# A change to a kernel

A Trainium2 kernel in raw Bass. Each change is traced through the code before it is run; then its result is given, and at the end why.

## The inputs

From the reference program:

~~~python
D_MODEL = 2048
BATCH = 1
SEQ = 256
DEPTH = 1
MIX_WIDTH = D_MODEL
DIFF_WIDTH = MIX_WIDTH // 2
MLA_WIDTH = MIX_WIDTH - DIFF_WIDTH
DH_DIFF = 64
DV_DIFF = 2 * DH_DIFF
H_DIFF = DIFF_WIDTH // DV_DIFF
QK_NOPE = 128
QK_ROPE = 64
QK_HEAD = QK_NOPE + QK_ROPE
V_MLA = 128
H_MLA = MLA_WIDTH // V_MLA
Q_LORA = 512
KV_LORA = 256
ROPE_THETA = 10000.0
D_FF = ((8 * D_MODEL + 3 * 256 - 1) // (3 * 256)) * 256
REL_BUCKETS = 32
REL_MAX_DIST = 128
Q_BLOCK = 128
EPS = 1e-6
Q_DIFF_COLS = H_DIFF * 2 * DH_DIFF
K_DIFF_COLS = H_DIFF * 2 * DH_DIFF
V_DIFF_COLS = H_DIFF * DV_DIFF
IN_COLS = Q_DIFF_COLS + K_DIFF_COLS + V_DIFF_COLS + Q_LORA + KV_LORA + QK_ROPE
MIX_WIDTH_2 = D_MODEL
GROUP_WIDTH = MIX_WIDTH_2 // 4
HEAD_DIM = 128
N_HEADS_PER_MIXER = GROUP_WIDTH // HEAD_DIM
CHUNK = 128
SHORT_CONV = 3
CONFORMER_CONV = 31
POOL_WINDOWS = (2, 4, 8, 16)
POOL_GROUP = GROUP_WIDTH // len(POOL_WINDOWS)
D_FF_2 = ((8 * D_MODEL // 3 + 255) // 256) * 256
PLE_DIM = 256
def setup_inputs(seed=0):
    out = dict(first_inputs(seed))
    for name, value in second_inputs(seed + 1).items():
        if name != "x":
            out[name + "_2"] = value
    return out
def setup_inputs(seed=0):
    import zlib
    import numpy as np
    out = dict(_drawn_inputs(seed))
    spreads = {}
    factors = {'g_norm1': 8.0,
     'g_q_diff': 8.0,
     'g_k_diff': 8.0,
     'lambda_vecs': 8.0,
     'g_subln': 24.021,
     'g_q_a': 8.0,
     'g_kv_a': 8.0,
     'g_q_mla': 8.0,
     'g_k_mla': 8.0,
     'g_norm2': 7.48,
     'sgu_ln_g_2': 49.6,
     'sgu_ln_b_2': 200.0,
     'sgu_b_2': 37.192,
     'cf_conv_b_2': 86.373,
     'cf_ln_g_2': 200.0,
     'cf_ln_b_2': 200.0,
     'norm_ple_g_2': 200.0,
     'norm_mix_g_2': 5.242,
     'pool_w_2': 3.689,
     'pool_scale_2': 8.0,
     'norm_ffn_g_2': 8.0,
     'p_2': 8.0,
     'w_ple_gate_2': 8.0,
     'w_ple_proj_2': 8.0}
    for name, (base, spread) in spreads.items():
        noise = np.random.default_rng([zlib.crc32(name.encode()), seed]).standard_normal(out[name].shape)
        drawn = base * np.exp(spread * noise) if base else spread * noise
        out[name] = __import__('jax').numpy.asarray(drawn.astype(out[name].dtype))
    for name, factor in factors.items():
        out[name] = (out[name] * factor).astype(out[name].dtype)
    return out
~~~

## The kernel

This version passes the check below. Parts that the changes do not touch are left out, as marked.

~~~python
import math
from contextlib import ExitStack
import concourse.bass as bass
import numpy as np
from concourse import mybir
F32 = mybir.dt.float32
F32R = mybir.dt.float32r
I32 = mybir.dt.int32
ALU = mybir.AluOpType
ACT = mybir.ActivationFunctionType
AX = mybir.AxisListType
P = 128
S = 256
TT = S // P
D = 2048
KT = D // P
NW = 512
PK = 2
UP = KT // PK
DFF = 5632
FFN_STEPS = DFF // NW
RAW, SPLIT = 6, 3
HEADS = 8
DH = 64
NOPE, ROPE, QK = 128, 64, 192
VW = 128
# ... lines 27 to 31 left out
ADA_GROUPS = tuple((0, 2, e) for e in range(EIGHTHS)) + ((3, 5, 1), (3, 5, 0), (2, 3, None))
ADA_FIRST = (0, 4, 8, 12, 16, 20, 24, 28, 32, 48, 64, 80)
ADA_PIECES = ADA_FIRST[-1]
ADA_BANK = 7
G_SHIFT2, G_GATE = 8, 10
FOLD_BEHIND = (26, 29, 32, 35, 38, 41, 44, 47, 51, 54, 56, 59, 61, 64, 67, 69)
FOLDED = range(ADA_FIRST[G_SHIFT2], ADA_FIRST[G_GATE], 2)
# ... lines 39 to 45 stand in the diff
GELU_C = math.sqrt(2.0 / math.pi)
CONF_TAPS, SHORT_TAPS = 31, 3
# ... lines 48 to 69 left out
def stages():
    sizes = (("in1", 8 * UP), ("q_b", 3 * 2), ("kv_b", 4), ("out1", 4 * UP),
             ("ffn1", FFN_STEPS * (2 * UP + 4 * 2)), ("in2", 8 * UP), ("out2", 4 * UP),
             ("ffn2", FFN_STEPS * (2 * UP + 4 * 2)), ("ple_g", 4 * UP))
# ... lines 74 to 76 left out
        n += size
    return first, n
# ... lines 79 to 85 stand in the diff
CONVENTIONAL = [(part, j) for part in (1, 0) for j in range(2 * GROUPS, UP)]
STEP_ORDER = (("b11", 0), ("c", 0), ("v", 0), ("b22", 0), ("c", 1), ("u", 0), ("c", 2), ("b21", 0), ("w", 0), ("z", 0), ("c", 3),
# ... lines 88 to 107 left out
    return next((FIRST[name] for name in ("ffn1", "ffn2") if FIRST[name] <= p < FIRST[name] + FFN_PIECES), None)
# ... lines 109 to 139 left out
LATE, LATE_TILES = 1, 4
MIX_TILES = [4 * g + k for g in MIX_ORDER for k in range(4)]
OUT2_PIECES = [(u, j) for first, end in ((0, 4), (4, 6), (6, 8)) for u in (0, 1) for j in range(first, end)] + \
    [(u, j) for u in (2, 3) for j in range(UP)]
OUT2_ENDS = (14, 16, 24, 32)
# ... lines 145 to 154 stand in the diff
    with ExitStack() as ctx:
        def sem(name):
            return ctx.enter_context(nc.semaphore(name))
        base = 16512
        def at(name, kb, shape, dt=F32):
            return nc.alloc_sbuf_tensor_at(name, shape, dt, offset=base + int(kb * 1024))
        x = at("x", 0, [P, TT, D])
        y = at("y", 16, [P, TT, D])
        raw = at("raw", 32, [P, RAW, PK, NW])
        w_lo = at("w_lo", 32, [P, RAW, PK, NW], F32R)
        w_hi = at("w_hi", 56, [P, SPLIT, PK, NW], F32R)
        fm_hi = at("fm_hi", 68, [P, KT, S], F32R)
        fm_lo = at("fm_lo", 84, [P, KT, S], F32R)
        fm_t = at("fm_t", 84, [P, KT, S])
        gate = at("gate", 100, [P, D])
# ... lines 170 to 176 left out
        gsub = at("gsub", 110.5, [P, KT])
# ... lines 178 to 186 left out
        rstd = at("rstd", 111.25, [P, 64])
# ... lines 188 to 231 left out
        evac2 = at("evac2", 197, [P, TT, NW])
# ... lines 233 to 235 left out
        part = at("part", 16, [P, 2, 4, S])
# ... lines 237 to 245 left out
        bn = at("bn", 106, [P, 8, 6])
        mean_var = at("mean_var", 106.25, [P, 8, 2])
# ... lines 248 to 253 stand in the diff
        emb_raw = [at(f"emb_raw{u}", 146 + 4 * u if u < 2 else 122 + 4 * u, [P, PK, NW]) for u in range(4)]
        emb_w_lo = [at(f"emb_w_lo{u}", 146 + 4 * u if u < 2 else 122 + 4 * u, [P, PK, NW], F32R) for u in range(4)]
        emb_w_hi = [at(f"emb_w_hi{u}", 154 + 4 * u if u < 2 else 130 + 4 * u, [P, PK, NW], F32R) for u in range(4)]
# ... lines 257 to 259 left out
        w_hi_more = [at(f"w_hi_more{k}", kb, [P, PK, NW], F32R) for k, kb in enumerate((178, 182, 100))]
        sum_kb = ((16, 28), (20, 138), (24, 142), (130, 134))
        sum_raw = [at(f"sum_raw{k}", kb[0], [P, PK, NW]) for k, kb in enumerate(sum_kb)]
        sum_w_lo = [at(f"sum_w_lo{k}", kb[0], [P, PK, NW], F32R) for k, kb in enumerate(sum_kb)]
        sum_w_hi = [at(f"sum_w_hi{k}", kb[1], [P, PK, NW], F32R) for k, kb in enumerate(sum_kb)]
        mixed_tiles = [at(f"mixed_tiles{k}", (20, 24)[k], [P, 4, PK, P]) for k in range(GROUPS)]
# ... lines 266 to 278 left out
        ps = ctx.enter_context(nc.psum_tensor("ps", [P, 8, NW], F32))
# ... lines 280 to 282 left out
        ada_used, rows_ready, c_ready, ada_folded = sem("ada_used"), sem("rows_ready"), sem("c_ready"), sem("ada_folded")
# ... lines 284 to 289 left out
        gate2_landed = [sem(f"gate2_landed{i}") for i in range(GATE2_RING)]
# ... lines 291 to 298 left out
        heads_turned, heads_copied, logits_done = sem("heads_turned"), sem("heads_copied"), sem("logits_done")
        maxes, exps_done, mix_ready = sem("maxes"), sem("exps_done"), sem("mix_ready")
        mix_turned, mix_copied, pv_done, pv_read = sem("mix_turned"), sem("mix_copied"), sem("pv_done"), sem("pv_read")
# ... lines 302 to 306 left out
        y_ready, sub_ready, sub_squared = sem("y_ready"), sem("sub_ready"), sem("sub_squared")
# ... lines 308 to 314 left out
        part_ready, part_hi, part_lo = sem("part_ready"), sem("part_hi"), sem("part_lo")
        tap_done, emb_tanh = sem("tap_done"), sem("emb_tanh")
# ... lines 317 to 322 stand in the diff
        emb_w_landed = [sem("emb_w_landed0"), sem("emb_w_landed1")]
        emb_hi_ready, emb_lo_ready, emb_summed = sem("emb_hi_ready"), sem("emb_lo_ready"), sem("emb_summed")
        block = ctx.enter_context(nc.Block())
        def sp_block2(sp, piece):
            def units(name, view, order):
                for n, u in enumerate(order):
                    for j in range(UP):
# ... lines 330 to 337 left out
                        if name == "ple_g" and (n, j) == (1, 0):
                            sp.wait_ge(pieces_used, FIRST["ple_g"])
# ... lines 340 to 358 left out
        def sp_ffn(sp, piece, name, g_view, u_view, d_view, between=None):
# ... lines 360 to 364 left out
            with sp.Fori(0, FFN_STEPS - 1) as i:
                for m in range(24):
                    p = i * 24 + f + 16 + m
                    slot = (f + 16 + m) % RAW
                    if m < 16:
                        part, j = step_source(m)
# ... lines 371 to 384 left out
        def _(sp):
# ... lines 386 to 409 left out
            def ada(n):
                if n - ADA in FOLDED:
                    sp.wait_ge(ada_folded, FOLDED.index(n - ADA) + 1)
# ... lines 413 to 415 left out
            def gate2_load(k):
                if k < GATE2_RING:
                    sp.wait_ge(ada_used, ada_steps(ADA_PIECES - GATE2_RING + k + 1))
                else:
                    sp.wait_ge(gate2_used, k - GATE2_RING + 1)
                sp.dma_start(ada_raw[:, 1 + k % GATE2_RING, :], io["w_gate2"][k]).then_inc(gate2_landed[k % GATE2_RING], 16)
# ... lines 422 to 432 left out
            for k in range(GATE2_HEADS + GATE2_RING):
                gate2_load(k)
                if k == GATE2_RING:
                    sp.wait_ge(ada_used, ada_steps(ADA_PIECES))
                    sp.dma_start(gate[:, :], bass.AP(io["b_ada"].tensor, 2 * D, [[0, P], [1, D]])).then_inc(bias_row_landed, 16)
# ... lines 438 to 443 left out
            sp.wait_ge(sub_squared, HEADS)
            sp.wait_ge(pv_read, HEADS)
# ... lines 446 to 453 stand in the diff
            sp.dma_start(gate2_bias[:, :], bass.AP(io["b_ada"].tensor, 5 * D, [[0, P], [1, D]])).then_inc(bias_row_landed, 16)
            def keep_embedding():
# ... lines 456 to 459 left out
        def act_block2(env, operand_hi, squares_x, operand_while):
            act, split, splits, split_body = env
            f, o = FIRST["in2"], FIRST["out2"]
            following = [f + AHEAD + LATE]
            def his(end):
                splits(following[0], end)
                following[0] = end
            def squares_last(u):
                cols = slice(u * NW, (u + 1) * NW)
# ... lines 469 to 499 left out
            for k in range(2):
                act.wait_ge(aux_filled, AUX["conf"] + k + 1)
                act.activation(padded[:, 2 * k:2 * k + 2, 30:30 + S],
                               ps[:, aux_bank(AUX["conf"] + k), :].rearrange("p (e t) -> p e t", e=2), ACT.Copy).then_inc(conf_padded, 1)
# ... lines 504 to 510 left out
            for k in range(2):
                act.wait_ge(aux_filled, AUX["pool"] + k + 1)
# ... lines 513 to 517 left out
            for k in range(2):
                act.wait_ge(aux_filled, AUX["pool_w"] + k + 1)
# ... lines 520 to 535 left out
            for k in range(2):
                act.wait_ge(aux_filled, AUX["su"] + k + 1)
# ... lines 538 to 546 left out
            act.activation(mix_part(1), part[:, 0, :, :], ACT.Copy).then_inc(part_hi, 1)
# ... lines 548 to 554 left out
            act.activation(mix_part(2), part[:, 1, :, :], ACT.Copy, scale=0.5).then_inc(part_hi, 1)
# ... lines 556 to 559 left out
            for u in range(4):
# ... lines 561 to 569 left out
                for t in range(TT):
                    if u == 3 and t == 0:
                        act.wait_ge(first_tile, 2)
                    elif u == 3:
                        act.wait_ge(pieces_used, PIECES)
# ... lines 575 to 590 left out
        def act_ffn(env, name, done, operand_while):
            act, split, splits, split_body = env
# ... lines 593 to 608 left out
            def sum_hi(i, kind, k):
                act.wait_ge(form_summed, (i + before) * 4 * GROUPS + SUMMED.index((kind, k)) + 1)
                q = sum_place(kind, k)
                act.activation(sum_w_hi[q][:, :, :], sum_raw[q][:, :, :], ACT.Copy).then_inc(form_hi, 1)
            def piece_hi(i, kind, k):
                if kind == "v":
                    act.wait_ge(form_summed, (i + before) * 4 * GROUPS + SUMMED.index((kind, k)) + 1)
# ... lines 616 to 619 left out
            def copy_second(i):
                act.wait_ge(form_used, (i + before + 1) * 3 * GROUPS + USED.index(("u", GROUPS - 1)) + 1)
# ... lines 622 to 677 left out
        def _(act):
# ... lines 679 to 684 left out
            def splits(a, b, width=NW):
                for p in range(a, min(b, PIECES)):
                    split(p, p, 16 * (p // RAW + 1), width)
# ... lines 688 to 691 left out
            def operand_hi(dst, gain, banks, first_bank, start=0, shift=None):
                for k in range(start, banks):
                    b = first_bank + k if isinstance(first_bank, int) else first_bank[k]
                    act.wait_ge(aux_filled, b + 1)
                    bank = ps[:, aux_bank(b), :]
                    for kt in (2 * k, 2 * k + 1):
                        src, scale = bank[:, kt % 2 * S:(kt % 2 + 1) * S], gain[:, kt:kt + 1]
                        if shift is None:
                            last = act.activation(dst[:, kt, :], src, ACT.Copy, scale=scale)
                        else:
                            last = act.activation(dst[:, kt, :], src, ACT.Identity, scale=scale, bias=shift[:, kt:kt + 1])
                    last.then_inc(stage_hi, 1)
            def squares_x(before, u):
                act.wait_ge(x_cols, before + u + 1)
                cols = slice(u * NW, (u + 1) * NW)
# ... lines 707 to 709 left out
            def operand_while(p, unit_pieces, before, bank, gain, late=True, ahead=0):
                if not ahead:
                    splits(p + AHEAD, p + 2 * unit_pieces + AHEAD)
                for u in range(4):
                    squares_x(before, u)
                    following = p + (2 + u) * unit_pieces + AHEAD
# ... lines 716 to 724 left out
            def scale_second(q):
                act.activation(y[:, 0, q * NW:(q + 1) * NW], x[:, 0, q * NW:(q + 1) * NW], ACT.Copy,
                               scale=rstd[:, 0:1]).then_inc(y_scaled, 1)
            act_ffn_env = (act, split, splits, split_body)
            act.dma_start(c_in[:, :], io["c"]).then_inc(c_landed, 16)
            act.dma_start(columns[:, :], io["cols"]).then_inc(small_landed, 16)
# ... lines 731 to 739 left out
            def scale_first(q):
                act.activation(y[:, 0, q * NW:(q + 1) * NW], x[:, 0, q * NW:(q + 1) * NW], ACT.Copy,
                               scale=rstd[:, 0:1]).then_inc(y_scaled, 1)
# ... lines 743 to 747 left out
            def copy_rows(group, dst):
                act.wait_ge(ada_used, sums_done(group))
                act.activation(dst, ps[:, ADA_BANK, :], ACT.Copy).then_inc(rows_ready, 1)
            def h1_hi(k):
                act.wait_ge(h1_ready, k + 1)
                act.activation(fm_hi[:, 2 * k:2 * k + 2, :], fm_t[:, 2 * k:2 * k + 2, :], ACT.Copy).then_inc(stage_hi, 1)
# ... lines 754 to 776 left out
            following = 64 + AHEAD
            for u in range(7):
# ... lines 779 to 781 left out
                following = min(74, end + AHEAD)
# ... lines 783 to 796 left out
            def copy_heads(n):
# ... lines 798 to 808 left out
                last.then_inc(heads_copied, 1)
# ... lines 810 to 836 left out
            for s in range(2 * HEADS + 1):
                if s == HEADS:
                    copy_rows(G_GATE, gate_rows[:, :])
                if s + 2 < 2 * HEADS:
# ... lines 841 to 846 stand in the diff
                    splits(FIRST["out1"], FIRST["out1"] + AHEAD)
                if 3 <= s < HEADS + 3:
                    n = s - 3
                    act.wait_ge(pv_read, n + 1)
                    for t in range(TT):
# ... lines 852 to 859 stand in the diff
                act.activation(emb_w_hi[u][:, :, :], emb_raw[u][:, :, :], ACT.Copy).then_inc(emb_hi_ready, 1)
            for u in range(4):
                if u < 2:
                    splits(82 + 8 * u + AHEAD, 90 + 8 * u + AHEAD)
                if u == 2:
                    for p in range(98 + AHEAD, f):
                        splits(p, p + 1)
                        if p < f - 3:
                            embedding_hi(p - 98 - AHEAD)
                    embedding_hi(2)
                    embedding_hi(3)
                cols = slice(u * NW, (u + 1) * NW)
# ... lines 872 to 905 left out
        def pool_block2(pool, rests, rest_loop):
# ... lines 907 to 913 left out
            pool.tensor_tensor(mix_lo[:, 4:8, :], part[:, 0, :, :], mix_hi[:, 4:8, :], ALU.subtract).then_inc(part_lo, 1)
            rests(FIRST["ple_g"], LO_PLE)
        @block.gpsimd
        def _(pool):
            def mla_operands():
# ... lines 919 to 930 left out
                def spread(width, t):
                    return rstd[:, 16 + 8 * t:24 + 8 * t].unsqueeze(2).to_broadcast([P, HEADS, width])
# ... lines 933 to 953 left out
                pool.sem_inc(mla_ready, 1)
            def rest(p, like, width=NW):
                slot = like % RAW
                pool.wait_ge(hi_ready, p + 1)
                pool.tensor_tensor(w_lo[:, slot, :, 0:width], raw[:, slot, :, 0:width], hi_tile(like)[:, :, 0:width],
                                   ALU.subtract).then_inc(lo_ready, 1)
            def rests(a, b, width=NW):
                for p in range(a, min(b, PIECES)):
                    rest(p, p, width)
# ... lines 963 to 965 left out
            def ada(n):
                if n - ADA in FOLDED:
                    pool.wait_ge(ada_folded, FOLDED.index(n - ADA) + 1)
# ... lines 969 to 977 left out
            pool.affine_select(out=ident[:, :], in_=ident[:, :], compare_op=ALU.not_equal, fill=1.0, base=0,
                               pattern=[[-1, P]], channel_multiplier=1).then_inc(consts_ready, 1)
# ... lines 980 to 985 stand in the diff
            mean_to_rstd, x_norm, operand_lo, copy_unit = env["mean_to_rstd"], env["x_norm"], env["operand_lo"], env["copy_unit"]
# ... lines 987 to 996 left out
            def drained(banks):
                for _ in range(banks):
                    aux()
                    dve.sem_inc(aux_drained, 1)
# ... lines 1001 to 1016 left out
            for k in range(2):
# ... lines 1018 to 1024 left out
                dve.sem_inc(aux_drained, 1)
            dve.sem_inc(part_lo, 1)
# ... lines 1027 to 1059 left out
            dve.tensor_tensor(v, v, sgu_b[:, :].unsqueeze(1).to_broadcast([P, TT, NW]), ALU.add).then_inc(v_ready, 1)
# ... lines 1061 to 1070 left out
            dve.sem_inc(su_ready, 1)
# ... lines 1072 to 1078 left out
            def short_taps(k):
# ... lines 1080 to 1091 left out
                dve.sem_inc(aux_drained, 1)
# ... lines 1093 to 1096 left out
            for k in range(2):
# ... lines 1098 to 1101 left out
                dve.sem_inc(aux_drained, 1)
            dve.sem_inc(part_lo, 1)
# ... lines 1104 to 1108 left out
            dve.sem_inc(aux_drained, 1)
            dve.sem_inc(conf_centred, 1)
# ... lines 1111 to 1116 left out
            dve.sem_inc(part_ready, 1)
# ... lines 1118 to 1121 left out
            dve.sem_inc(aux_drained, 1)
# ... lines 1123 to 1125 left out
            dve.sem_inc(conf_y, 1)
# ... lines 1127 to 1134 left out
            dve.sem_inc(part_ready, 1)
# ... lines 1136 to 1140 left out
            for u in range(4):
# ... lines 1142 to 1148 left out
                dve.sem_inc(x_cols, 1)
# ... lines 1150 to 1165 left out
            def final_tile(t):
# ... lines 1167 to 1172 left out
                dve.sem_inc(rstd_ready, 1)
# ... lines 1174 to 1177 left out
            for u in range(4):
                cols = slice(u * NW, (u + 1) * NW)
                lows(min(FIRST["ple_g"] + UP * (u + 1) + AHEAD, PIECES))
                for t in range(TT):
# ... lines 1182 to 1184 left out
                    if t == TT - 1:
                        dve.sem_inc(unit_read, 1)
                    dve.tensor_tensor(x[:, t, cols], x[:, t, cols], e, ALU.add).then_inc(x_cols, 1)
# ... lines 1188 to 1195 left out
        def dve_ffn(env, name, done, next_gain):
# ... lines 1197 to 1199 left out
            def mix_operands(k):
# ... lines 1201 to 1208 left out
                dve.sem_inc(mixed_raw, 1)
# ... lines 1210 to 1389 left out
            def add_step(i, d):
# ... lines 1391 to 1393 left out
                cols, to = slice(d * NW, (d + 1) * NW), x if done else ungated
# ... lines 1395 to 1397 left out
            def settle(d):
                cols = slice(d * NW, (d + 1) * NW)
# ... lines 1400 to 1402 left out
            def gated_add(d, b, n, m):
                cols = slice(d * NW, (d + 1) * NW)
# ... lines 1405 to 1419 left out
            rest = env["rest"]
            def rests(a, b):
                for p in range(a, b):
                    rest(p)
# ... lines 1424 to 1457 left out
        def _(dve):
# ... lines 1459 to 1496 left out
            def operand_lo(hi, lo, gain, banks, start=0):
                for k in range(start, banks):
                    bank = aux()
                    counts["stage"] += 1
                    dve.wait_ge(stage_hi, counts["stage"])
                    for kt in (2 * k, 2 * k + 1):
                        last = dve.scalar_tensor_tensor(lo[:, kt, :], bank[:, kt % 2 * S:(kt % 2 + 1) * S], gain[:, kt:kt + 1],
                                                        hi[:, kt, :], ALU.mult, ALU.subtract)
                    last.then_inc(stage_lo, 1)
                    dve.wait_ge(stage_lo, counts["stage"])
                    dve.sem_inc(aux_drained, 1)
            def h2_lo(k):
# ... lines 1509 to 1518 left out
                dve.tensor_tensor(fm_lo[:, 2 * k:2 * k + 2, :].rearrange("p k t -> p (k t)"), stage[:, k % 4, :],
                                  fm_hi[:, 2 * k:2 * k + 2, :].rearrange("p k t -> p (k t)"), ALU.subtract).then_inc(stage_lo, 1)
            def rest(p):
                slot, width = p % RAW, in1_width(p) if p < FIRST["q_b"] else NW
                dve.wait_ge(hi_ready, p + 1)
                dve.tensor_tensor(w_lo[:, slot, :, 0:width], raw[:, slot, :, 0:width], hi_tile(p)[:, :, 0:width],
                                  ALU.subtract).then_inc(lo_dve, 1)
            def modulation(half, shift, shift_bias, gain, scale_bias, norm_gain):
                bank = aux().rearrange("p (b q r) -> p q b r", b=4, q=4)
                cols = slice(8 * half, 8 * half + 8)
# ... lines 1529 to 1532 left out
                dve.sem_inc(aux_drained, 1)
# ... lines 1534 to 1540 left out
            def modulation1(e):
                bank = aux().rearrange("p (b q r) -> p b q r", b=4, q=4)
                cols = slice(2 * e, 2 * e + 2)
                link(dve.tensor_reduce(rtmp[:, 0:4], bank[:, :, :, 0], AX.X, ALU.add))
                dve.sem_inc(aux_drained, 1)
# ... lines 1546 to 1569 left out
            env = dict(dve=dve, link=link, rest=rest, aux=aux, rsqrt=rsqrt, mean_to_rstd=mean_to_rstd, x_norm=x_norm,
                       operand_lo=operand_lo, lows=lows, copy_unit=copy_unit, counts=counts)
            dve.sem_inc(down_read, LEAD)
            dve.sem_inc(form_used, 3 * GROUPS)
# ... lines 1574 to 1576 left out
            dve.tensor_copy(c_wide[:, :, :], c_act[:, :].unsqueeze(2).to_broadcast([P, KT, 32])).then_inc(c_ready, 1)
            dve.wait_ge(sumsq_act, 1)
            mean_to_rstd(2, D)
            dve.sem_inc(rstd_ready, 1)
# ... lines 1581 to 1602 left out
            for a in range(2):
                link(dve.scalar_tensor_tensor(lam_junk[:, :], lam_rows[:, 2 * a, :], 1.0, lam_rows[:, 2 * a + 1, :],
                                              ALU.mult, ALU.mult, accum_out=lam[:, 2 + a:3 + a]))
                dve.sem_inc(lam_ready, 1)
# ... lines 1607 to 1647 left out
            for p in range(AHEAD, FIRST["out1"]):
# ... lines 1649 to 1669 left out
                if p == 55:
                    qk_sums(1)
                    dve.sem_inc(qkv_read, 1)
# ... lines 1673 to 1682 left out
            dve.sem_inc(qkv_read, 1)
# ... lines 1684 to 1695 left out
            def spread(col, width):
                return rstd[:, col:col + HEADS].unsqueeze(2).to_broadcast([P, HEADS, width])
# ... lines 1698 to 1716 left out
            def combine(n):
                q = n % 2
                dve.wait_ge(exps_done, n + 1)
                if n >= 2:
                    dve.wait_ge(pv_read, n - 1)
# ... lines 1722 to 1731 left out
            def read_pv(n):
                dve.wait_ge(pv_done, n + 1)
                src = ps[:, 5, 0:TT * VW].rearrange("p (t d) -> p t d", t=TT)
                for t in range(TT):
                    last = dve.tensor_scalar(y[:, t, n * VW:(n + 1) * VW], src[:, t, :], row_inv[:, n % 2, t:t + 1], None, ALU.mult)
                last.then_inc(pv_read, 1)
            def gate2_piece(k):
                piece = ada_raw[:, 1 + k % GATE2_RING, :]
                dve.wait_ge(gate2_landed[k % GATE2_RING], 16 * (k // GATE2_RING + 1))
                if k == 0:
                    dve.wait_ge(ada_used, ada_steps(ADA_PIECES))
                    dve.tensor_scalar(gate2[:, :], piece, c_act[:, 0:1], None, ALU.mult).then_inc(gate2_used, 1)
# ... lines 1744 to 1749 stand in the diff
                    logits(s + 1)
                if s >= 2:
# ... lines 1752 to 1755 left out
                    latent_sums()
                if s == 1:
# ... lines 1758 to 1780 stand in the diff
                    bank = aux()
                    dve.tensor_tensor(row[:, q * NW:(q + 1) * NW], bank, bias_row[:, q * NW:(q + 1) * NW], ALU.add)\
                       .then_inc(aux_drained, 1)
                dve.wait_ge(aux_drained, counts["aux"])
            for u in range(4):
                end = FIRST["out1"] + UP * (u + 1)
                for p in range(following, min(end + AHEAD, FIRST["ffn1"])):
                    rest(p)
                    if u == 3 and p == following:
# ... lines 1790 to 1798 stand in the diff
                if u == 3:
                    cols = slice(u * NW, (u + 1) * NW)
                    embedding_lo(2)
                    for t in range(TT):
                        if t == 1:
                            embedding_lo(3)
                        if t == 0:
# ... lines 1806 to 1812 stand in the diff
                    dve.sem_inc(unit_read, 1)
# ... lines 1814 to 1820 stand in the diff
                    last = dve.tensor_tensor(x[:, t, u * NW:(u + 1) * NW], x[:, t, u * NW:(u + 1) * NW], evac2[:, t, :], ALU.add)
                last.then_inc(x_ready, 1)
# ... lines 1823 to 1825 left out
            rest(FIRST["ffn1"])
            h2_lo(0)
            h2_lo(1)
            rest(FIRST["ffn1"] + 1)
            h2_lo(2)
            h2_lo(3)
            rest(FIRST["ffn1"] + 2)
# ... lines 1833 to 1842 left out
        def pe_block2(env, counts):
            pe, fill, turn_tiles, turn_y, product, unit, unit_by_tiles = (env[k] for k in ("pe", "fill", "turn_tiles", "turn_y", "product", "unit", "unit_by_tiles"))
            f = FIRST["in2"]
            def z_unit(n, part=None):
                if n == 0:
                    pe.wait_ge(down_read, LEAD + 4 * FFN_STEPS - 1)
                    b = 2 * (N_OUT1 % 2)
                    banks = (ps[:, b, :], ps[:, b + 1, :])
# ... lines 1851 to 1941 left out
        def pe_ffn(env, name, done, units, aux_before, operand_after):
            pe, product = env["pe"], env["product"]
            f = FIRST[name]
            a, before = f + 2 * UP, FFN_STEPS - 1 if done else 0
            def gate_first():
                banks, early = (ps[:, 0, :], ps[:, 1, :]), range(LATE_TILES)
# ... lines 1948 to 1970 left out
            def conventional(i, m, k):
                part, j = CONVENTIONAL[k]
# ... lines 1973 to 1995 left out
            def sum_wait(i, kind, k):
                pe.wait_ge(form_lo, (i + before) * 3 * GROUPS + USED.index((kind, k)) + 1)
# ... lines 1998 to 2077 left out
        def _(pe):
# ... lines 2079 to 2086 left out
            def turn_tiles(banks, src, start=0):
                for k in range(start, banks):
                    bank = fill()
                    for e in range(2):
                        for t in range(TT):
                            last = pe.transpose(bank[:, e * S + t * P:e * S + (t + 1) * P], src(2 * k + e, t), ident[:, :])
                    last.then_inc(aux_filled, 1)
            def turn_y(n, start=0, banks=8):
                def src(kt, t):
                    if t == 0 and kt % 4 == 0:
                        pe.wait_ge(y_scaled, 4 * (n - 1) + kt // 4 + 1)
# ... lines 2098 to 2103 stand in the diff
                    piece = like + kt // PK
                    tile = MIX_TILES[kt] if mixers else kt
                    if mixers and kt % 4 == 0:
                        pe.wait_ge(part_lo, kt // 4 + 1)
                    if kt % PK == 0:
                        if operand_after is not None:
                            pe.wait_ge(stage_lo, operand_after + kt // 2 + 1)
                        by_dve, count = low_count(piece)
# ... lines 2112 to 2118 stand in the diff
                        last.then_inc(pieces_used, 1)
                return last
            def unit(r, hi, lo, kts, p, width=NW, operand_after=None, mixers=False, part=None):
                if r >= 2 and (part is None or part.start == 0):
                    pe.wait_ge(unit_read, r - 1)
                product(hi, lo, kts, p, (ps[:, 2 * (r % 2), :], ps[:, 2 * (r % 2) + 1, :]), width, None, operand_after, mixers, part)
            def unit_by_tiles(r, hi, lo, p, late):
                early = KT - PK * late
                unit(r, hi, lo, KT, p, part=range(0, early))
                banks = (ps[:, 2 * (r % 2), :], ps[:, 2 * (r % 2) + 1, :])
                product(hi, lo, KT, p, banks, part=range(early, KT), tiles=(0,)).then_inc(first_tile, 1)
                product(hi, lo, KT, p, banks, part=range(early, KT), tiles=(1,))
            def ada(n):
# ... lines 2132 to 2137 left out
                if m == 0 and group:
                    pe.wait_ge(rows_ready, group)
                if n < ADA_FIRST[G_GATE]:
                    pe.wait_ge(ada_landed[n % ADA], 16 * (n // ADA + 1))
                else:
                    pe.wait_ge(gate_landed[n % ADA], 16 * ((n - ADA_FIRST[G_GATE]) // ADA + 1))
# ... lines 2144 to 2148 left out
            def ada_fold():
                pe.wait_ge(ada_folded, len(FOLDED))
                pe.wait_ge(rows_ready, G_SHIFT2 + 1)
# ... lines 2152 to 2155 left out
            def turn_columns(group):
                pe.wait_ge(rows_ready, group + 1)
# ... lines 2158 to 2177 left out
            def in1(p):
                r, j = in1_piece(p)
                bank, width = IN1_BANKS[r], in1_width(p)
                product(fm_hi, fm_lo, KT, p - j, (ps[:, bank, :], ps[:, bank + 1, :]), width, operand_after=OPERANDS["h1"],
                        part=range(PK * j, PK * j + PK))
# ... lines 2183 to 2233 left out
            def turn_heads(n):
# ... lines 2235 to 2237 left out
                else:
                    pe.wait_ge(heads_copied, n)
# ... lines 2240 to 2256 left out
            def head_logits(n):
                q = n % 2
                pe.wait_ge(heads_copied, n + 1)
# ... lines 2260 to 2292 left out
            def head_values(n):
                pe.wait_ge(mix_copied, n + 1)
                if n >= 1:
                    pe.wait_ge(pv_read, n)
                for t in range(TT):
                    for k in range(2):
                        v = qkv[:, k, 2048 + n * VW:2048 + (n + 1) * VW] if n < HEADS else kv_mla[:, k, n - HEADS, NOPE:NOPE + VW]
# ... lines 2300 to 2305 stand in the diff
            for s in range(2 * HEADS + 2):
                if s + 2 < 2 * HEADS and s + 2 != HEADS:
# ... lines 2308 to 2311 left out
                    head_values(s - 2)
                if 1 <= s <= 2 * HEADS:
# ... lines 2314 to 2331 stand in the diff
                    pe.wait_ge(p_landed, 16)
                    turn_tiles(1, lambda kt, t: p_rows[:, t, kt * P:(kt + 1) * P])
            def embedding_unit(u):
                r = N_PLE + u
                pe.wait_ge(unit_read, r - 1)
                if u == 0:
                    pe.wait_ge(stage_lo, OPERANDS["p"] + 1)
                pe.wait_ge(emb_lo_ready, u + 1)
                for kt in range(PK):
# ... lines 2341 to 2366 left out
    for first, end, part in ADA_GROUPS:
# ... lines 2368 to 2421 left out
~~~

## The check

Each version is built for the chip and then run in the instruction-level simulator with its race detector on. The run must end, and the outputs must be finite and agree with the reference within bounds. A version can fail by a data race, a semaphore race, a deadlock, NaN or inf, wrong values, a read of memory that it has not written, or a refusal by the build. The simulator fills memory that was never written with NaN and refuses most reads of bytes that still belong to an earlier tile.

## Change 1, to the kernel above

~~~diff
--- before.py
+++ after.py
@@ -39,7 +39,9 @@
 def ada_steps(n):
     return n - sum(k < n for k in FOLDED) + (n >= ADA_FIRST[G_GATE])
 GATE2_RING = ADA - 1
-GATE2_HEADS = 5
+GATE2_STEPS = (8, 9, 10, 12, 13)
+GATE2_HEADS = len(GATE2_STEPS)
+GATE2_BEHIND = tuple(range(84, 103, 2))
 def ada_group(n):
     return next(g for g in range(len(ADA_GROUPS)) if n < ADA_FIRST[g + 1])
 AHEAD = SPLIT
@@ -79,7 +81,7 @@
 FIRST, PIECES = stages()
 LO_DVE = FIRST["ffn1"] + AHEAD
 LO_MIX, LO_POOL, LO_PLE = FIRST["in2"] + 6, FIRST["ffn2"] + UP, FIRST["ple_g"] + 6
-LOW_RANGES = ((FIRST["in2"] - 3, True), (LO_MIX, False), (FIRST["ple_g"], True), (LO_PLE, False), (PIECES, True))
+LOW_RANGES = ((FIRST["out1"], True), (FIRST["out1"] + AHEAD, False), (FIRST["in2"] - 3, True), (LO_MIX, False), (FIRST["ple_g"], True), (LO_PLE, False), (PIECES, True))
 FFN_PIECES = FFN_STEPS * (2 * UP + 4 * 2)
 FFN_HI = 6
 GROUPS = 2
@@ -145,10 +147,15 @@
 LEAD = 4
 AUX = {"cols": (2, 9, 10, 11, 12, 13, 14, 15, 19, 20), "cq": 16, "ckv": 18, "mix1": 21, "gate": 29, "p": 33, "gate2": (34, 35, 40, 41), "h2": (36, 37, 38, 39, 42, 43, 44, 45), "in2": 46, "conf": 54, "pool": 57, "pool_w": 59, "su": 65, "ffn2": 71, "ple": 79}
 OPERANDS = {"h1": 0, "cq": 8, "ckv": 10, "mix1": 11, "p": 19, "h2": 20, "in2": 28, "ffn2": 36, "ple": 44}
+EARLY_TURNS, EARLY_BANK, FIRST_OUT1 = 5, 1, (3, ADA_BANK)
 def aux_bank(b):
     if b in AUX["cols"][:EIGHTHS]:
         return 6
-    return 4 + b % (3 if b < AUX["mix1"] else 4)
+    if AUX["mix1"] <= b < AUX["mix1"] + EARLY_TURNS:
+        return EARLY_BANK
+    return 4 + b % (3 if b < AUX["p"] else 4)
+def out1_banks(u):
+    return FIRST_OUT1 if u == 0 else (2 * ((15 + u) % 2), 2 * ((15 + u) % 2) + 1)
 def aux_before(b):
     return next((k for k in range(b - 1, -1, -1) if aux_bank(k) == aux_bank(b)), None)
 def build(nc, io):
@@ -248,6 +255,7 @@
         pool_m = at("pool_m", 197, [P, TT, 4, S])
         sgu_wt = at("sgu_wt", 186.75, [P, 4, P])
         pool_w = at("pool_w", 205, [P, 4, P])
+        early_lo = at("early_lo", 162, [P, 8, S], F32R)
         p_rows = at("p_rows", 201, [P, TT, S])
         p_hi = at("p_hi", 203, [P, 2, S], F32R)
         p_lo = at("p_lo", 205, [P, 2, S], F32R)
@@ -317,6 +325,7 @@
         last_act, last_dve, first_tile, last_gated = sem("last_act"), sem("last_dve"), sem("first_tile"), sem("last_gated")
         emb_spilled, emb_landed = sem("emb_spilled"), sem("emb_landed")
         form_summed, form_hi, form_lo, form_used = sem("form_summed"), sem("form_hi"), sem("form_lo"), sem("form_used")
+        sub_rstd = sem("sub_rstd")
         sum_copied, drain_step, drained, settled = sem("sum_copied"), sem("drain_step"), sem("drained"), sem("settled")
         gate_read, up_read = sem("gate_read"), sem("up_read")
         mixed_raw, mixed_hi_ready, mixed_lo_ready = sem("mixed_raw"), sem("mixed_hi_ready"), sem("mixed_lo_ready")
@@ -446,8 +455,8 @@
             embedding_weights(0)
             for m in range(RAW, 4 * UP):
                 weights(FIRST["out1"] + m)
-                if m % 2 == 1 and 9 <= m <= 23:
-                    gate2_load(GATE2_HEADS + GATE2_RING + (m - 9) // 2)
+                if m % 2 == 1 and 11 <= m <= 25:
+                    gate2_load(GATE2_HEADS + GATE2_RING + (m - 11) // 2)
             sp.wait_ge(gate2_used, KT - 1)
             embedding_weights(1)
             sp.wait_ge(gate2_used, KT)
@@ -841,6 +850,8 @@
                     copy_heads(s + 2)
                 if s < 2 * HEADS:
                     exps(s)
+                if s >= 2 * HEADS - 2:
+                    operand_hi(fm_hi, gsub, s - 2 * HEADS + 3, AUX["mix1"], s - 2 * HEADS + 2)
                 if s >= 1:
                     copy_mix(s - 1)
                 if s == 2:
@@ -852,8 +863,10 @@
                         last = act.activation(qkv[:, t, n * VW:(n + 1) * VW], y[:, t, n * VW:(n + 1) * VW], ACT.Square,
                                               accum_out=ssq[:, 48 + 8 * t + n:49 + 8 * t + n])
                     last.then_inc(sub_squared, 1)
-            operand_hi(fm_hi, gsub, 8, AUX["mix1"])
-            splits(74 + AHEAD, 82 + AHEAD)
+            for j in range(3, UP):
+                operand_hi(fm_hi, gsub, j + 1, AUX["mix1"], j)
+                splits(74 + j, 75 + j)
+            splits(82, 82 + AHEAD)
             f = FIRST["ffn1"]
             def embedding_hi(u):
                 act.wait_ge(emb_w_landed[u // 2], 32)
@@ -980,6 +993,12 @@
             for n in range(ADA, ADA_FIRST[G_GATE]):
                 ada(n)
             mla_operands()
+            pool.wait_ge(pv_read, HEADS)
+            rests(FIRST["out1"], FIRST["out1"] + AHEAD)
+            pool.wait_ge(sub_rstd, 1)
+            for t in range(TT):
+                v = y[:, t, 0:1024].rearrange("p (h d) -> p h d", d=VW)
+                pool.tensor_tensor(v, v, rstd[:, 8 * t:8 * t + HEADS].unsqueeze(2).to_broadcast([P, HEADS, VW]), ALU.mult).then_inc(sub_ready, 1)
             pool_block2(pool, rests, rest_loop)
         def dve_block2(env):
             dve, link, aux, rsqrt = env["dve"], env["link"], env["aux"], env["rsqrt"]
@@ -1744,6 +1763,8 @@
                     return
                 dve.wait_ge(gate2_used, k)
                 dve.scalar_tensor_tensor(gate2[:, :], piece, c_act[:, k:k + 1], gate2[:, :], ALU.mult, ALU.add).then_inc(gate2_used, 1)
+            def early_operand_lo(j):
+                operand_lo(fm_hi, early_lo if j < 4 else fm_lo, gsub, j + 1, j)
             logits(0)
             for s in range(2 * HEADS + 2):
                 if s + 1 < 2 * HEADS:
@@ -1758,23 +1779,25 @@
                     mean_to_rstd(32, QK)
                     dve.sem_inc(mla_rstd, 1)
                     link(dve.tensor_scalar(q_scale[:, :, :].rearrange("p t h -> p (t h)"), rstd[:, 0:16], QK ** -0.5, None, ALU.mult))
-                if HEADS <= s < HEADS + GATE2_HEADS:
-                    gate2_piece(s - HEADS)
-                if HEADS < s <= HEADS + AHEAD:
-                    rest(FIRST["out1"] + s - HEADS - 1)
-                if s == 12:
+                if s in GATE2_STEPS:
+                    gate2_piece(GATE2_STEPS.index(s))
+                if s >= 2 * HEADS - 2:
+                    early_operand_lo(s - 2 * HEADS + 2)
+                if s == HEADS + 3:
                     dve.wait_ge(sub_squared, HEADS)
                     link(dve.tensor_scalar(ssq[:, 0:16], ssq[:, 48:64], 1.0 / VW, EPS, ALU.mult, ALU.add))
                     rsqrt(rstd[:, 0:16], ssq[:, 0:16], rtmp[:, 0:16])
-                if s in (13, 14):
-                    t = s - 13
-                    v = y[:, t, 0:1024].rearrange("p (h d) -> p h d", d=VW)
-                    dve.tensor_tensor(v, v, spread(8 * t, VW), ALU.mult).then_inc(sub_ready, 1)
-            operand_lo(fm_hi, fm_lo, gsub, 8)
+                    dve.sem_inc(sub_rstd, 1)
+            for j in range(SPLIT, UP):
+                rest(FIRST["out1"] + j)
+                if j + 1 < UP:
+                    early_operand_lo(j + 1)
+                if j == UP - 2:
+                    gate2_piece(GATE2_HEADS)
             def embedding_lo(u):
                 dve.wait_ge(emb_hi_ready, u + 1)
                 dve.tensor_tensor(emb_w_lo[u][:, :, :], emb_raw[u][:, :, :], emb_w_hi[u][:, :, :], ALU.subtract).then_inc(emb_lo_ready, 1)
-            following = FIRST["out1"] + AHEAD
+            following = FIRST["out1"] + UP
             def add_gate(row, bias_row, landed, parts=range(4)):
                 dve.wait_ge(bias_row_landed, landed)
                 for q in parts:
@@ -1790,9 +1813,8 @@
                         operand_lo(p_hi, p_lo, unit_gain, 1)
                     if u == 3 and following < p < following + 3:
                         embedding_lo(p - following - 1)
-                    k = p - FIRST["out1"] - AHEAD
-                    if k % 2 == 1 and GATE2_HEADS + k // 2 < KT:
-                        gate2_piece(GATE2_HEADS + k // 2)
+                    if p in GATE2_BEHIND:
+                        gate2_piece(GATE2_HEADS + 1 + GATE2_BEHIND.index(p))
                 following = end + AHEAD
                 if u == 0:
                     add_gate(gate, gate, 16)
@@ -1806,7 +1828,7 @@
                             dve.wait_ge(first_tile, 1)
                         else:
                             dve.wait_ge(pieces_used, end)
-                        dve.tensor_tensor(evac2[:, t, :], ps[:, 2 * ((15 + u) % 2) + t, :], gate[:, cols], ALU.mult).then_inc(last_gated, 1)
+                        dve.tensor_tensor(evac2[:, t, :], ps[:, out1_banks(u)[t], :], gate[:, cols], ALU.mult).then_inc(last_gated, 1)
                         dve.wait_ge(last_gated, t + 1)
                         dve.tensor_tensor(x[:, t, cols], x[:, t, cols], evac2[:, t, :], ALU.add).then_inc(x_ready, 1)
                     dve.wait_ge(x_ready, 5)
@@ -1814,7 +1836,7 @@
                     continue
                 dve.wait_ge(pieces_used, end)
                 for t in range(TT):
-                    last = dve.tensor_tensor(evac2[:, t, :], ps[:, 2 * ((15 + u) % 2) + t, :], gate[:, u * NW:(u + 1) * NW], ALU.mult)
+                    last = dve.tensor_tensor(evac2[:, t, :], ps[:, out1_banks(u)[t], :], gate[:, u * NW:(u + 1) * NW], ALU.mult)
                 last.then_inc(unit_read, 1)
                 dve.wait_ge(unit_read, 16 + u)
                 for t in range(TT):
@@ -2098,6 +2120,10 @@
                         pe.wait_ge(y_ready, 4 * (n - 1) + kt // 4 + 1)
                     return y[:, t, kt * P:(kt + 1) * P]
                 turn_tiles(banks, src, start)
+            def lo_tile(lo, tile):
+                if isinstance(lo, tuple):
+                    return lo[0][:, tile, :] if tile < 8 else lo[1][:, tile, :]
+                return lo[:, tile, :]
             def product(hi, lo, kts, p, banks, width=NW, like=None, operand_after=None, mixers=False, part=None, tiles=range(TT)):
                 like = p if like is None else like
                 for kt in part or range(kts):
@@ -2112,7 +2138,7 @@
                         pe.wait_ge(lo_dve if by_dve else lo_ready, p + (kt // PK + count - piece))
                     wh, wl = hi_tile(piece)[:, kt % PK, 0:width], w_lo[:, piece % RAW, kt % PK, 0:width]
                     for t in tiles:
-                        h, l = hi[:, tile, t * P:(t + 1) * P], lo[:, tile, t * P:(t + 1) * P]
+                        h, l = hi[:, tile, t * P:(t + 1) * P], lo_tile(lo, tile)[:, t * P:(t + 1) * P]
                         for k, (a, b) in enumerate(((h, wh), (l, wh), (h, wl))):
                             last = pe.matmul(banks[t][:, 0:width], a, b, start=kt == 0 and k == 0, stop=kt == kts - 1 and k == 2)
                     if kt % PK == PK - 1 and tiles[-1] == TT - 1:
@@ -2300,6 +2326,11 @@
                         last = pe.matmul(ps[:, 5, t * VW:(t + 1) * VW], mixed_t[:, n % 2, k, t * P:(t + 1) * P], v,
                                          start=k == 0, stop=k == 1)
                 last.then_inc(pv_done, 1)
+            def y_tile(kt, t):
+                return y[:, t, kt * P:(kt + 1) * P]
+            def out1_piece(j):
+                banks = tuple(ps[:, b, :] for b in FIRST_OUT1)
+                product(fm_hi, (early_lo, fm_lo), KT, FIRST["out1"], banks, operand_after=OPERANDS["mix1"], part=range(PK * j, PK * j + PK))
             turn_heads(0)
             turn_heads(1)
             head_logits(0)
@@ -2314,18 +2345,29 @@
                     turn_mix(s - 1)
                 if s + 2 == HEADS:
                     turn_heads(HEADS)
+                if s == 2 * HEADS - 3:
+                    pe.wait_ge(sub_ready, TT)
+                    pe.wait_ge(heads_copied, 2 * HEADS - 1)
+                if s == 2 * HEADS - 1:
+                    pe.wait_ge(rows_ready, G_GATE + 1)
+                if s >= 2 * HEADS - 1:
+                    out1_piece(s - 2 * HEADS + 1)
+                if s >= 2 * HEADS - 3:
+                    turn_tiles(s - 2 * HEADS + 4, y_tile, s - 2 * HEADS + 3)
                 if s < HEADS:
                     ada(ADA_FIRST[G_GATE] + 2 * s)
                     ada(ADA_FIRST[G_GATE] + 2 * s + 1)
             pe.wait_ge(pv_read, 2 * HEADS)
-            pe.wait_ge(rows_ready, G_GATE + 1)
-            pe.wait_ge(sub_ready, TT)
-            turn_tiles(8, lambda kt, t: y[:, t, kt * P:(kt + 1) * P])
+            for j in range(3, UP):
+                if j + 2 < UP:
+                    turn_tiles(j + 3, y_tile, j + 2)
+                out1_piece(j)
             for u in range(4):
                 if u == 3:
-                    unit_by_tiles(15 + u, fm_hi, fm_lo, FIRST["out1"] + UP * u, SPLIT)
+                    unit_by_tiles(15 + u, fm_hi, (early_lo, fm_lo), FIRST["out1"] + UP * u, SPLIT)
                     continue
-                unit(15 + u, fm_hi, fm_lo, KT, FIRST["out1"] + UP * u, operand_after=OPERANDS["mix1"] if u == 0 else None)
+                if u:
+                    unit(15 + u, fm_hi, (early_lo, fm_lo), KT, FIRST["out1"] + UP * u)
                 if u == 0:
                     spread_gate(gate_rows)
                 if u == 1:
~~~

### Trace

1. Hunks in order.
- Constants: GATE2_STEPS, GATE2_BEHIND; LOW_RANGES gives pieces 74..76 to GpSimd.
- `aux_bank`: fills 21..25 in bank 1, fills 26..32 by %3. `out1_banks`: unit 0 in banks 3 and 7.
- New buffer `early_lo` (162 KB, 8 KB), new semaphore `sub_rstd`.
- SP: gate2 loads two pieces later.
- ScalarE: `operand_hi` 0..2 at s=14..16, the rest interleaved with splits.
- GpSimd: rests 74..76 and the sub-norm multiply of `y`.
- VectorE: early lows, rsqrt at s=11, moved rests and gate2 pieces, evacuation banks.
- PE: `lo_tile`, `out1_piece`, early turns; unit 0 removed.

2. Numbers. UP=8, AHEAD=3, RAW=6; in1 64, q_b 6, kv_b 4, so out1 starts at 74 and ffn1 at 106. The old gate2 loads, 5+RING+8=16, give RING=3 and ADA=4. Gate2 pieces now: 0..4 at s=8,9,10,12,13; 5 at j=6; `range(84,103,2)` has 10 entries, so 6..15. All 16 occur once and in order, as `wait_ge(gate2_used, k)` needs.

3. Can the SP queue stall on gate2? Load 7 needs gate2_used 5 (s=13). Load 8 at m=11 follows weights(85) and needs 6, the piece after `rest(80)`; piece 80 loaded at m=6. Load 9 (m=13) needs 7, given at p=84, loaded at m=10. Load 10 (m=15) needs piece 7 at p=86, loaded at m=12. Load 15 (m=25, after weight 99) needs 13, piece 12 at p=96. The wait for 15 needs piece 14 at p=100; the wait for 16 needs p=102, inside u=3's range 101..105. Every needed weight precedes its load in the queue.

4. Coverage of the lows. VectorE rests to 73, GpSimd 74..76, VectorE 77..81 in the j loop, then `following = FIRST["out1"] + UP` = 82. No piece is missed or doubled. PE's wait in `product` takes engine and count from `low_count(piece)`, whose body is left out but evidently goes by LOW_RANGES, which already changes engine later. Counters on VectorE fall by 3 after this; other sites with counts of their own are left out.

5. GpSimd's new work. Rests wait hi_ready 75..77; ScalarE split those pieces from `if s == 2`. The multiply reads `rstd[:,0:16]`; VectorE runs rsqrt at s=11 and then `dve.sem_inc(sub_rstd, 1)`. Is the increment behind completion? The same form follows `mean_to_rstd` for rstd_ready, but rsqrt's tail is left out; formerly its result was also read by a later VectorE instruction. The sub_squared 8 it needs comes from ScalarE s=10 (n=7, pv_read 8 from VectorE s=9), before s=11. So the squares of `y` finish first. Concurrent `read_pv(n>=8)` writes columns from 1024 up, while GpSimd touches 0:1024. Operands are all SBUF, so the Trainium skill's PSUM ban on GpSimd (PSUM page) is kept. Two increments meet `wait_ge(sub_ready, TT)`.

6. Turns through bank 1. PE: turn 0 at s=13, 1 at 14, 2 at 15, 3 at 16, 4 at 17, then 5,6,7 at j=3,4,5. Turn 1 waits for fill 21 drained, at VectorE s=14, after ScalarE's `operand_hi(0)` at s=14, which needs only turn 0. At s=15 PE runs piece 0, then turn 2 behind VectorE's low 1, whose hi stands at ScalarE s=15 after exps(15), needing turn 1 only. At s=16 VectorE reads head 14 before low 2, and PE issues `head_values(14)` before piece 1. At s=17 low 3 waits for ScalarE's first post-loop hi, needing turn 3 from PE s=16; turn 4 follows it. No ring forms.

7. After the loop. split(77) needs pieces_used 75 (s=15), split(78) 76, split(79) 77 (s=17), split(80) 78. PE at j=3 runs turn 5, then piece 77 with rest(77) and low 3. Turn 6 precedes piece 78, turn 7 precedes piece 79, so low 7 (before rest 81) needs only PE through piece 78, whose rest and low 4 are already queued earlier. split(81) needs used 79, that is piece 78. The chain advances.

8. Does turning read unfinished `y`? Tiles 0..7 wait for sub_ready. Turn 4 reads tiles 8,9 at s=17, after `head_values(15)` waited pv_read 15. Turn 7 reads heads 14,15 after pv_read 16.

9. Bank conflicts. The PSUM page states that two engines on one bank and quadrant collide. Bank 1: the wait heads_copied 15 at s=13 puts ScalarE past its earlier exps; which banks the logits hold is left out. ScalarE and VectorE reads of a fill are separated by stage_hi, and the next fill by aux_drained. Bank 7: rows_ready G_GATE+1 precedes piece 0, and the gate sums end at s=7. Fills 26, 27, 28 use banks 6, 4, 5: pv_read 16 covers bank 5, mix_copied 16 the mix path, heads_copied 16 the heads.

10. Later bank reuse. Unit 1 writes banks 0,1: fill 25 was drained before low 4's sem passed for piece 4 (the bank read raises stage_lo, which PE waited for). Unit 2 writes 2,3 after unit_read 16, which is unit 0's read of 3 and 7. Dropping unit(15) drops its unit_read 14; `unit(16)` waits 15. Gate fills 29..32 take 6,4,5,6: fill 32 waits for 29 drained. VectorE's add_gate comes after rests 82..84; split(84) needs used 82, complete before the spread. Fill 35 returns to bank 7; it needs complete gate2, so it lies past unit 2's wait.

11. Operand indexing. Lows 0..3 write `early_lo` tiles 0..7, lows 4..7 `fm_lo` tiles 8..15; `lo_tile` reads the same split. The start flag is set at kt=0,k=0 only, and one group per bank stays open across pieces, so the has_written rule of the PSUM page is respected. Stage counts run 12..19, matching OPERANDS["mix1"]=11 and "p"=19.

12. Placement. `early_lo` covers 162..170 KB. Printed embedding buffers end at 162 and w_hi_more starts at 178. The attention buffers, and any reader of `fm_hi` 68..74 KB at s>=14, are declared or used in left-out lines; no printed line shows an overlap.

13. Weighing. Printed queues, counts, banks and indices close. The riskiest new access is PE's early write of out1 sums in bank 7 beside live attention, closed by `pe.wait_ge(rows_ready, G_GATE + 1)`. What stays open is unseen placement at 162 KB and under `fm_hi`, where an unordered overlap could be a data race. The forecast is a pass.

Verdict before the run: it passes the check (chance of passing: 75 in 100).

### Result

The version passed the check.

## Why change 1 passed

A near version deadlocked:

~~~text
DeadlockException: Deadlock detected!
simulate(): machine quiescent with 41 timeline(s) still parked — deadlock:
  core 0 I-1796: parked on SemWait { wait: SyncWait { sync_type: semaphore, id: 102, ant_name: Some("raw_landed2"), wait_mode: sem_ge_imm, wait_value: Some(240), wait_reg: None }, receive_overhead_ns: 4 }
  core 0 I-3464: parked on SemWait { wait: SyncWait { sync_type: semaphore, id: 216, ant_name: Some("settled"), wait_mode: sem_ge_imm, wait_value: Some(1), wait_reg: None }, receive_overhead_ns: 8 }
[cut]
~~~

From that version to this one:

~~~diff
--- before.py
+++ after.py
@@ -42,5 +42,5 @@
 GATE2_STEPS = (8, 9, 10, 12, 13)
 GATE2_HEADS = len(GATE2_STEPS)
-GATE2_BEHIND = tuple(range(86, 105, 2))
+GATE2_BEHIND = tuple(range(84, 103, 2))
 def ada_group(n):
     return next(g for g in range(len(ADA_GROUPS)) if n < ADA_FIRST[g + 1])
@@ -456,6 +456,6 @@
             for m in range(RAW, 4 * UP):
                 weights(FIRST["out1"] + m)
-                if m % 2 == 1 and 9 <= m <= 23:
-                    gate2_load(GATE2_HEADS + GATE2_RING + (m - 9) // 2)
+                if m % 2 == 1 and 11 <= m <= 25:
+                    gate2_load(GATE2_HEADS + GATE2_RING + (m - 11) // 2)
             sp.wait_ge(gate2_used, KT - 1)
             embedding_weights(1)
@@ -994,4 +994,5 @@
                 ada(n)
             mla_operands()
+            pool.wait_ge(pv_read, HEADS)
             rests(FIRST["out1"], FIRST["out1"] + AHEAD)
             pool.wait_ge(sub_rstd, 1)
~~~

The riskiest place is the gate2 ring, where the SP queue interleaves `weights` with `gate2_load`. A load k past the ring waits for `gate2_used` at k-2 (ring of 3), and for loads from 8 on VectorE raises that count only behind a `rest(p)`, which needs piece p loaded by the same SP queue.

Here load 8 sits at m=11 and needs 6, from the piece behind `rest(80)` (m=6). Load 9 at m=13 needs 7, from p=84 (m=10). In general load 8+i at m=11+2i needs, for i≥1, the piece at m=8+2i, already issued. `GATE2_BEHIND = tuple(range(84, 103, 2))` and `11 <= m <= 25` keep it so.

The near version put load 9 at m=11 and gate2 piece 6 behind p=86, which is m=12. SP waits for 7, VectorE waits for split 86, and ScalarE waits for weight 86. The message fits: `raw_landed2` at 240 is 16*(86//6+1) in slot 86%6=2, so weight 86 never landed. The park on `settled` is likely downstream. By the code, moving either line alone would break this cycle (not run).

The rule comes from the code: an in-order issuing queue must not wait on progress that needs its own later load. The added `pool.wait_ge(pv_read, HEADS)` is not in this cycle.

The trace in hindsight. The forecast was right. Step 3 decided it: load 8 at m=11 needs 6, load 9 at m=13 needs 7 from p=84, load 15 at m=25 needs 13 from p=96, all recounted and correct. It is exactly the cycle that the near version fell into. 

Step 4 ("evidently goes by LOW_RANGES"), step 5 (tail of `rsqrt`), step 7 (slot waits of `split`) and step 9 (logits banks) rested partly on left-out lines. Step 5 passed over the added `pool.wait_ge(pv_read, HEADS)`.

The result settles for the simulator the doubts on placement of `early_lo` at 162 KB, early use of `fm_hi` and the completion behind `sub_rstd`; the chip is not run.

To carry over. When ring loads and weight loads share one issuing queue, and either the load slots or the consuming steps move, check for each ring load that the consumer step it waits on needs only weights issued earlier on that queue.
